# A change to a kernel

A Trainium2 kernel in raw Bass. Each change is traced through the code before it is run; then its result is given, and at the end why.

## The inputs

From the reference program:

~~~python
D_MODEL = 1024
BATCH = 1
SEQ = 256
DEPTH = 2
HEAD_DIM = 64
N_HEADS_A = 8
N_HEADS_B = 8
N_KV_B = 2
GQA_GROUP = N_HEADS_B // N_KV_B
DILATED_BRANCHES = ((128, 1), (512, 4), (2048, 16))
SWA_WINDOW = 128
BLK = 128
ROPE_THETA = 10000.0
D_FF = 3584
N_EXPERTS = 8
TOP_K = 2
RMS_EPS = 1e-5
WIDTH_A = N_HEADS_A * HEAD_DIM
WIDTH_B = N_HEADS_B * HEAD_DIM
KV_WIDTH_B = N_KV_B * HEAD_DIM
MIX_WIDTH = WIDTH_A + WIDTH_B
IN_SIZES = (WIDTH_A, WIDTH_A, WIDTH_A, WIDTH_B, KV_WIDTH_B, KV_WIDTH_B)
IN_WIDTH = sum(IN_SIZES)
IN_SPLITS = tuple(int(c) for c in np.cumsum(IN_SIZES)[:-1])
N_DENSE = (DEPTH + 1) // 2
N_MOE = DEPTH // 2
DEPTH_2 = 1
CTX_LEN = 256
GRID_W = 64
N_HEADS = 8
D_ATTN = N_HEADS * 2 * HEAD_DIM
D_HYENA = D_MODEL
SHORT_CONV = 3
FILTER_EMB = 33
FILTER_ORDER = 64
DECAY_TARGET = 1e-2
FAST_DECAY_PCT = 0.3
SLOW_DECAY_PCT = 1.5
D_FF_2 = 2816
Q_BLOCK = 128
N_MOD = 9
N_PROJ = 3 * D_HYENA + 3 * D_ATTN + 2 * D_MODEL
EPS = 1e-6
_drawn_inputs = setup_inputs
def setup_inputs(seed=0):
    out = dict(first_inputs(seed))
    for name, value in second_inputs(seed + 1).items():
        if name != "x":
            out[name + "_2"] = value
    return out
def setup_inputs(seed=0):
    import zlib
    import numpy as np
    out = dict(_drawn_inputs(seed))
    spreads = {}
    factors = {'mix_norm_a': 3.757,
     'mix_norm_b': 3.913,
     'sinks': 4.783,
     'ffn_norm': 3.191,
     'final_norm': 2.795,
     'b_ada_2': 3.733,
     'norm_g_2': 4.8,
     'hy_conv_b_2': 36.881,
     'filt_b1_2': 4.479,
     'filt_b2_2': 4.377,
     'filt_b3_2': 3.135,
     'filt_freq_2': 8.0,
     'lambda_k1_2': 24.632,
     'subln_g_2': 64.0,
     'lambda_q2_2': 3.835,
     'lambda_k2_2': 6.613}
    for name, (base, spread) in spreads.items():
        noise = np.random.default_rng([zlib.crc32(name.encode()), seed]).standard_normal(out[name].shape)
        drawn = base * np.exp(spread * noise) if base else spread * noise
        out[name] = jnp.asarray(drawn.astype(out[name].dtype))
    for name, factor in factors.items():
        out[name] = (out[name] * factor).astype(out[name].dtype)
    return out
~~~

## The kernel

This version passes the check below. Parts that the changes do not touch are left out, as marked.

~~~python
import math
from contextlib import ExitStack
import numpy as np
import concourse.bass as bass
from concourse import mybir
F32 = mybir.dt.float32
F32R = mybir.dt.float32r
I32 = mybir.dt.int32
U32 = mybir.dt.uint32
ALU = mybir.AluOpType
ACT = mybir.ActivationFunctionType
X = mybir.AxisListType.X
P = 128
SEQ = 256
D = 1024
KC = D // P
TILES = SEQ // P
HD = 64
THETA = 10000.0
FF = 3584
FF2 = 2816
NE = 8
QKV = 2304
BW = 512
FB = 256
NB1 = FF // FB
NB2 = FF2 // FB
NADA = 9 * D // BW
SCALE = HD ** -0.5
LAM_INIT = 0.8 - 0.6 * math.exp(-0.3 * 0)
NEG = -1.0e30
MAGIC = 1.5 * 2.0 ** 23
C1, C2 = 6.28125, float(np.float32(2 * math.pi - 6.28125))
# ... lines 34 to 39 stand in the diff
    parts["ident"] = np.eye(P)
    parts["ones"] = np.ones((P, P))
    i = np.arange(L)[:, None]
    j = np.arange(L)[None, :]
# ... lines 44 to 52 left out
    parts["inv"] = np.broadcast_to(inv, (P, HD // 2))
    sel = np.zeros((P, 2 * P))
    sel[0::32, :P] = 1
    sel[1::32, P:] = 1
# ... lines 57 to 62 stand in the diff
    inv2 = np.float32(THETA) ** (-np.arange(0, half, 2, dtype=np.float32) / np.float32(half))
    t = np.arange(L)
    ang = np.stack([(t // 64).astype(np.float32)[:, None] * inv2, (t % 64).astype(np.float32)[:, None] * inv2], 1)
# ... lines 66 to 71 left out
    tt = t[:, None]
# ... lines 73 to 109 left out
def build(nc, t, out, AT1, N1, AT2, N2):
    ctx = ExitStack()
    with ctx:
        def sb(name, shape, dt=F32):
            return ctx.enter_context(nc.sbuf_tensor(name, shape, dt))
        def sem(name):
            return ctx.enter_context(nc.semaphore(name))
        x = sb("x", [P, TILES, D])
        cs = sb("cs", [P, TILES, D])
        with nc.sbuf_tensor("hTR", [P, KC, SEQ], F32R) as hTR:
            pass
        hT = sb("hT", [P, KC, SEQ])
        with nc.sbuf_tensor("hcTR", [P, KC, SEQ], F32R) as hcTR:
            pass
        hcT = sb("hcT", [P, KC, SEQ])
        with nc.sbuf_tensor("xnR", [P, TILES, D], F32R) as xnR:
            pass
        xn = sb("xn", [P, TILES, D])
        with nc.sbuf_tensor("ringL", [P, 2, KC, BW], F32R) as ringL:
            pass
        ringA = sb("ringA", [P, 2, KC, BW])
        with nc.sbuf_tensor("ringH", [P, 2, KC // 2, BW], F32R) as ringH:
# ... lines 132 to 153 left out
        small = sb("small", [P, 512])
        idx8 = sb("idx8", [P, TILES, 8], U32)
        gates = sb("gates", [P, NE, TILES])
        slots = sb("slots", [P, NE, TILES])
# ... lines 158 to 163 stand in the diff
        with nc.sbuf_tensor("arenaR", [P, AR_N], F32R) as arenaR:
            pass
        with nc.sbuf_tensor("xs", [P, 2, KC, SEQ], F32R) as xs:
# ... lines 167 to 174 left out
        def ar(off, *shape):
            n = int(np.prod(shape))
            assert off + n <= AR_N, (off, n)
            v = arena[:, off:off + n]
            if len(shape) == 1:
                return v
            if len(shape) == 2:
                return v.rearrange("p (a b) -> p a b", a=shape[0])
            return v.rearrange("p (a b c) -> p a b c", a=shape[0], b=shape[1])
# ... lines 184 to 197 left out
        by_rows = lambda v: v.rearrange("p k n -> p (k n)").rearrange("p (q n) -> p q n", q=FB // P)
        def down_home(p, b):
# ... lines 200 to 209 stand in the diff
        sgW, hhW = (hT[:, k:k + 4, :].rearrange("p k n -> p (k n)").rearrange("p (t n) -> p t n", t=TILES) for k in (0, 4))
        KF = ar(0, 5, D)
        c2 = ar(5120, N2)
# ... lines 213 to 233 left out
        split_c = [xnR[:, :, :].rearrange("p t n -> p (t n)").rearrange("p (k n) -> p k n", k=KC), hcTR]
# ... lines 235 to 248 left out
        ps = ctx.enter_context(nc.psum_tensor("ps", [P, 8, 512], F32))
        def k1(name):
            o, n = AT1[name]
            return c1[:, o:o + n]
# ... lines 253 to 255 left out
        ident = k1("ident")
        ones = k1("ones")
        ident_in, consts_in, vecs_in, ctx_in, rows_in, pos_in = (sem(n) for n in ("ident_in", "consts_in", "vecs_in", "ctx_in", "rows_in", "pos_in"))
# ... lines 259 to 268 left out
        x_ready, x_tile, eps_ready = sem("x_ready"), sem("x_tile"), sem("eps_ready")
        pn_std, pn_xn, pn_tp, pn_hi, pn_lo = (sem(n) for n in ("pn_std", "pn_xn", "pn_tp", "pn_hi", "pn_lo"))
        nrm_std, nrm_xn, nt_tp, nt_act, nt_dve = (sem(n) for n in ("nrm_std", "nrm_xn", "nt_tp", "nt_act", "nt_dve"))
        pj_act, pj_dve = sem("pj_act"), sem("pj_dve")
        silu_done, h_ready, tp_done, hdT_ready, down_done, acc_free = (sem(n) for n in ("silu_done", "h_ready", "tp_done", "hdT_ready", "down_done", "acc_free"))
# ... lines 274 to 276 left out
        xs_high, xs_split, xr_high, xr_split, xg_high, xg_split = (sem(n) for n in ("xs_high", "xs_split", "xr_high", "xr_split", "xg_high", "xg_split"))
        gcol_ready = sem("gcol_ready")
        rope_ready, qt_tp, qt_act, qt_dve = (sem(n) for n in ("rope_ready", "qt_tp", "qt_act", "qt_dve"))
# ... lines 280 to 288 stand in the diff
        lam_ready, sl_sq, sl_std = sem("lam_ready"), sem("sl_sq"), sem("sl_std")
# ... lines 290 to 296 stand in the diff
        out_done = sem("out_done")
        a, b, s, f, ja, jd, q, xc = 0, 0, 0, 0, 0, 0, 0, 0
        ph = {}
# ... lines 300 to 359 left out
        XR = {n: i + 1 for i, n in enumerate(["out0", "dense", "out1", "moe", "final", "ff0c", "ff0x"])}
        SQ = {n: i + 1 for i, n in enumerate(["ff0c", "final", "ff0c_out", "mixc", "ff0x_out", "mixx"])}
        PN, at = {}, dict(std=0, xn=0, tp=0, hi=0, lo=0)
# ... lines 363 to 384 left out
        def pairs(eng, nb, first=0, straight=False):
            lo, hi = first // 2, nb // 2
# ... lines 387 to 398 left out
        def blocks(eng, nb, body, head=1):
# ... lines 400 to 412 left out
        def ffn_count(p, T, e, i, u, tt, back=0):
            return e * (2 * p["nb"]) + i * 4 + (2 * u + (tt + 1) * (2 // T) - 2 * back + p["s"])
        def thru(p, T, e, i, u, tt, back=0):
# ... lines 416 to 428 left out
            def done(self, ins):
                ins.then_inc(self.sm, 1)
                self.n += 1
                self.eng.wait_ge(self.sm, self.n)
# ... lines 433 to 459 left out
                def A(n, i, u):
                    a0 = p["a"] + u
                    for h in range(2):
                        if isinstance(i, int) and i == 0 and a0 - 2 not in SPLIT:
                            half_free(a0, h)
                        else:
                            sp.wait_ge(A_split, e * (2 * nb) + i * 4 + (2 * (p["q"] + u) - 3 + h))
                        sl = slice(4 * h, 4 * h + 4)
                        sp.dma_start(ringA[:, a0 % 2, sl, 0:FB], w2d(wg)[:, sl, bass.ds(n * FB, FB)]).then_inc(A_full[a0 % 2][h], 16)
                        sp.dma_start(ringA[:, a0 % 2, sl, FB:BW], w2d(wu)[:, sl, bass.ds(n * FB, FB)]).then_inc(A_full[a0 % 2][h], 16)
# ... lines 470 to 500 left out
                def A(e, i, u):
                    a0 = p["a"] + u
                    for h in range(2):
                        if isinstance(e, int) and e == 0 and isinstance(i, int) and i == 0:
                            half_free(a0, h)
                        else:
                            sp.wait_ge(A_split, e * (2 * nb) + i * 4 + (2 * (p["q"] + u) - 3 + h))
                        sl = slice(4 * h, 4 * h + 4)
                        sp.dma_start(ringA[:, a0 % 2, sl, :], w2d((wg, wu)[u](e))[:, sl, bass.ds(i * BW, BW)]).then_inc(A_full[a0 % 2][h], 16)
# ... lines 510 to 616 left out
        def _(pe):
            mm = nc.tensor.matmul
            tr = nc.tensor.transpose
            def idle_products(n):
                for _ in range(n):
                    mm(ps[:, 0, :], ident, c1[:, 0:BW], start=True, stop=True)
# ... lines 623 to 637 left out
            def turn_rows(nm, tt, hf):
                p = PN[nm]
                pe.wait_ge(pn_xn, p["xn"] + (2 * hf + tt if p["mixed"] else tt) + 1)
                for j in range(4):
                    last = tr(ps[:, rows_bank(nm, tt, hf), j * P:(j + 1) * P], tokens(nm)[:, tt, (4 * hf + j) * P:(4 * hf + j + 1) * P], ident)
                last.then_inc(pn_tp, 1)
# ... lines 644 to 787 left out
            moe = ph["moe"]
            def gate_or_up(e, i, u, h, T, lhs, ready, rows_split_):
                for tt in range(T):
                    bank = u if T == 1 else 2 * u + tt
# ... lines 792 to 826 left out
            def down_part(e, i, u, T, weights=None, qs=range(2)):
                first = isinstance(i, int) and i == 0 and u == 0
# ... lines 829 to 850 left out
            def gather_first():
                pe.wait_ge(sel_ready, 1)
                for half in range(2):
                    for k in range(4):
                        for tt in range(TILES):
                            o = (4 * half + k) * P
                            last = mm(ps[:, 6 + half, k * P:(k + 1) * P], xn[:, tt, o:o + P], sel[:, tt, :], start=tt == 0, stop=tt == TILES - 1)
# ... lines 858 to 895 stand in the diff
                    if not u and not lead:
                        turn_pair(e, i - 1)
                    gate_or_up(e, i, u, 1, 1, lambda l, tt, k: xgs[:, l, k, :], 2 * e + 1, xg_split)
# ... lines 899 to 905 stand in the diff
                        down_part(e, i, 1, 1, last_home)
# ... lines 907 to 911 left out
            def spread_row(n, bank=1):
# ... lines 913 to 921 left out
                else:
                    for q, (g, who) in enumerate(GATE_OF[m]):
                        pe.wait_ge(spread_copied, units_before(n) + q)
                        mm(ps[:, bank, :], k1("pick")[:, who * P:(who + 1) * P], arow[:, n % 2, :], start=True, stop=True).then_inc(spread, 1)
# ... lines 926 to 939 left out
            def heads(l):
                def head(h):
# ... lines 942 to 945 left out
                def turn_heads(c):
                    pe.wait_ge(rope_ready, 3 * l + (1 if c < 8 else 2 if c < 12 else 3))
                    before = c // 2 - 1 if c < 8 else 3 if c < 10 else c // 2
# ... lines 949 to 1068 left out
            before, c0 = k1("before"), 2 * NE
# ... lines 1070 to 1074 left out
            last.then_inc(slot_mm, 1)
            spread_row(16, 5)
            spread_row(17, 4)
            pe.wait_ge(most_ready, 2)
            with pe.If(pe.value_load(most[0:1, 0:1], min_val=0, max_val=SEQ) < CAP + 1):
                gather_first()
                expert(0)
# ... lines 1082 to 1105 stand in the diff
                a0 = p["a"] + q // 2
                if q >= 2:
# ... lines 1108 to 1115 left out
            def filter_layer(j):
# ... lines 1117 to 1120 left out
                mm(ps[0:64, 2, 0:SEQ], flt[0:kk, 64 * j:64 * j + 64], rhs, start=True, stop=True).then_inc(f_mm, 1)
# ... lines 1122 to 1266 left out
            def gates_part(n):
                p, tile, half = ph["gt2"], n // 2, n % 2
                tt, bank = tile % 2, 1 + 2 * (tile % 2)
# ... lines 1270 to 1342 left out
        def _(pool):
            G = nc.gpsimd
            ch = Chain(pool, pool_step)
            ch.done(G.memset(blank, 0.0))
# ... lines 1347 to 1352 stand in the diff
                last = G.tensor_tensor(modT[:, j, :, :], modT[:, j, :, :], vcol[:, 2, 8 * m:8 * m + 8].unsqueeze(2).broadcast_to([P, KC, 2]), ALU.add)
            ch.done(last)
            for j in range(3):
                for who in range(2):
                    ch.done(G.tensor_scalar(adaS[:, j, who, :], modT[:, 2 * j + 1, :, who], 1.0, None, ALU.add))
# ... lines 1358 to 1368 stand in the diff
                pool.dma_start(vec_row, t["b_ada_2"][bias * D:(bias + 1) * D].partition_broadcast(P)).then_inc(gain_in, 16)
                pool.wait_ge(gain_in, 32 * w + 16)
# ... lines 1371 to 1378 left out
                pool.sem_inc(mods_ready, 1)
        @block.scalar
        def _(act):
# ... lines 1382 to 1462 left out
            def feed(p, T, e=0, ahead=False, head=1, leads=True, drains=True, before=None, within=None, split_rows=None, early=False):
# ... lines 1464 to 1556 left out
            def down_high(e, i, u, dst=None, back=1):
# ... lines 1558 to 1563 left out
                A(Bs[:, :, 0, :] if dst is None else dst, ringB[:, b0 % 2, :, :], ACT.Copy).then_inc(B_high, 1)
# ... lines 1565 to 1577 left out
            def context_high(h):
                act.wait_ge(nt_act, 4 * (call["ff0c"] + 1))
                act.wait_ge(nt_dve, 4 * (call["ff0c"] + 1))
                A(split_c[0][:, 4 * h:4 * h + 4, :], hcT[:, 4 * h:4 * h + 4, :], ACT.Copy).then_inc(xs_high, 1)
            def rows_part(e, h):
# ... lines 1583 to 1591 stand in the diff
                    if n == 0 and final:
                        act.wait_ge(gathered, 2 * NE)
                    if n in (0, 1) and final:
# ... lines 1595 to 1597 left out
                def body(i, u, last):
# ... lines 1599 to 1604 left out
                    if last and final:
# ... lines 1606 to 1608 left out
                        act.wait_ge(tile_done, e * (2 * NB1) + nxt[0] * 4 + TILES_THROUGH[ph["moe"]["a"] - 1])
# ... lines 1610 to 1639 left out
            def mod_cols(j, who):
                return lambda k: adaS[:, j, who, k:k + 1], lambda k: modT[:, 2 * j, k, who:who + 1]
# ... lines 1642 to 1770 left out
            act.wait_ge(most_ready, 2)
# ... lines 1772 to 1778 left out
            with act.Else():
                act.wait_ge(pn_lo, PN["ffn1"]["lo"] + 2)
# ... lines 1781 to 1787 left out
            def acc_squares(nm, *turned):
                act.wait_ge(*turned)
# ... lines 1790 to 1812 stand in the diff
                    nc.scalar.preload_act_table(ACT.Silu)
            def context_end(n):
                if n == 1:
# ... lines 1816 to 1822 stand in the diff
            stats(call["mixx"], [(x_ready, XR["ff0x"])], lambda tt: x[:, tt, :], eps=1e-6)
            def context_out(q):
                n, tt = q // 2, q % 2
                act.wait_ge(tile_done, ph["kvc"]["td"] + q + 1)
                A((Vc if n < 2 else Kc)[:, tt, (n % 2) * BW:(n % 2 + 1) * BW], ps[:, tt, :], ACT.Copy).then_inc(pj_act, 1)
# ... lines 1828 to 1830 left out
            def filter_decay(tt):
                if tt:
                    act.wait_ge(f_h, tt)
                A(decay, k2("absdelta"), ACT.Exp, scale=k2("negt")[:, tt:tt + 1]).then_inc(f_dec, 1)
# ... lines 1835 to 1899 left out
            def weigh(n):
# ... lines 1901 to 1903 left out
                for m in range(2):
                    last = A(E2[:, n % 2, m, :], ps[:, 4 + 2 * (n % 2) + m, :], ACT.Exp, bias=small[:, 400 + 2 * (n % 2) + m:401 + 2 * (n % 2) + m],
                             scale=SCALE, accum_out=small[:, 404 + 2 * (n % 2) + m:405 + 2 * (n % 2) + m])
# ... lines 1907 to 1998 left out
        def _(dve):
# ... lines 2000 to 2079 left out
            def feed(p, T, e=0, ahead=False, head=1, leads=True, drains=True, after=None, within=None, split_rows=None, settles=True, early=False):
                nb = p["nb"]
                def hidden(i, u):
                    for tt in range(T):
                        buf = tt if T == 2 else u
                        dve.wait_ge(hd_high, ffn_count(p, T, e, i, u, tt))
                        flat = lambda v: v.rearrange("p a b -> p (a b)")
                        V.tensor_tensor(flat(hds[:, buf, 1, :, :]), ps[:, 2 + tt, 0:FB], f32(flat(hds[:, buf, 0, :, :])), ALU.subtract).then_inc(hdT_ready, 2 // T)
                def body(i, u, last):
                    if not (leads and isinstance(i, int) and i == 0 and u == 0):
                        hidden(*((i, 0) if u else (i - 1, 1)))
                    if within and isinstance(i, int):
                        within(2 * i + u)
                    nxt = (i + 1, 0) if u else (i, 1)
                    if early and isinstance(i, int) and i == 0 and u == 0:
                        dve.wait_ge(A_high, 2 * (p["q"] + 1) + 1)
                        V.tensor_tensor(Bs[:, :, 1, :], by_rows(ringA[:, (p["a"] + 1) % 2, 0:4, :]), f32(Bs[:, :, 0, :]), ALU.subtract).then_inc(A_split, 1)
                    elif not last or ahead:
                        A_parts(p, e, *nxt, 0)
                    if last and split_rows:
                        split_rows(0)
                    if last and drains:
                        dve.wait_ge(B_high, e * nb + i * 2 + (p["b"] + u + 1))
                        hi, lo = down_home(p, p["b"] + u)
                        V.tensor_tensor(lo, ringB[:, (p["b"] + u) % 2, :, :], f32(hi), ALU.subtract).then_inc(B_low, 1)
                    for tt in range(T):
                        buf = tt if T == 2 else u
                        dve.wait_ge(silu_done, ffn_count(p, T, e, i, u, tt))
                        v = ffn_count(p, T, e, i, u, tt, 3 - T)
                        if started(v):
                            dve.wait_ge(tp_done, v)
                        V.tensor_tensor(hh[:, buf, :], sg[:, buf, :], ps[:, buf, FB:BW], ALU.mult).then_inc(h_ready, 2 // T)
                    if not last or ahead:
                        A_parts(p, e, *nxt, 1)
                    if last and split_rows:
                        split_rows(1)
                    if last and drains:
                        hidden(i, u)
                    else:
                        dve.wait_ge(B_high, e * nb + i * 2 + (p["b"] + u + 1))
                        V.tensor_tensor(Bs[:, :, 1, :], ringB[:, (p["b"] + u) % 2, :, :], f32(Bs[:, :, 0, :]), ALU.subtract).then_inc(B_low, 1)
                    if after and isinstance(i, int):
                        after(2 * i + u)
                blocks(dve, nb, body, head)
                if drains and settles:
                    dve.wait_ge(down_done, e * (2 * nb) + (p["s"] + 2 * nb))
            def unit_low(e, i, u, h):
                A_parts(ph["moe"], e, i, u, h)
            def part_low(e, i, u, T, bank=2):
                flat = lambda v: v.rearrange("p a b -> p (a b)")
                for tt in range(T):
                    buf = u if T == 1 else tt
                    dve.wait_ge(hd_high, ffn_count(ph["moe"], T, e, i, u, tt))
                    V.tensor_tensor(flat(hds[:, buf, 1, :, :]), ps[:, bank if T == 1 else tt, 0:FB], f32(flat(hds[:, buf, 0, :, :])), ALU.subtract).then_inc(hdT_ready, 2 // T)
            def pair_low(e, i):
                dve.wait_ge(hd_high, ffn_count(ph["moe"], 1, e, i, 1, 0))
                V.tensor_tensor(hds[:, :, 1, :, :], ps[:, 2, :].rearrange("p (u q c) -> p u q c", u=2, q=2), f32(hds[:, :, 0, :, :]), ALU.subtract).then_inc(hdT_ready, 4)
            def gate_times_up(e, i, T):
                p = ph["moe"]
                for tt in range(T):
# ... lines 2140 to 2144 left out
                    flat = lambda w: w[:, :, :].rearrange("p u n -> p (u n)")
                    V.tensor_tensor(flat(hh) if T == 1 else hhW[:, tt, :], flat(sg) if T == 1 else sgW[:, tt, :], ps[:, 1 if T == 1 else 2 + tt, :], ALU.mult).then_inc(h_ready, 4 // T)
            def down_low(e, i, u, dst=None):
                p = ph["moe"]
                dve.wait_ge(B_high, e * NB1 + i * 2 + (p["b"] + u + 1))
                hi, lo = (Bs[:, :, 0, :], Bs[:, :, 1, :]) if dst is None else dst
# ... lines 2151 to 2168 stand in the diff
                    last = V.scalar_tensor_tensor(at[:, tt, :], k1("iota")[:, 0:NE], float(P), slots[:, :, tt], ALU.mult, ALU.add)
                last.then_inc(placed, 1)
                dve.wait_ge(placed, 1)
                for j in range(2 * TILES):
                    last = V.scalar_tensor_tensor(hit[:, j, :], k1("iota")[:, 0:NE], ixf[:, j % 2, j // 2:j // 2 + 1], at[:, j % 2, :], ALU.is_equal, ALU.mult)
                last.then_inc(placed, 1)
                dve.wait_ge(placed, 2)
# ... lines 2176 to 2191 stand in the diff
            def expert(e):
                first, final = isinstance(e, int) and e == 0, isinstance(e, int) and e == NE - 1
# ... lines 2194 to 2220 stand in the diff
                        part_low(e, i, 0, 1)
# ... lines 2222 to 2228 stand in the diff
                    if last and not final:
                        rows_part(e + 1, 0)
# ... lines 2231 to 2241 left out
                blocks(dve, NB1, body, 3)
                if final:
                    dve.wait_ge(down_done, e * (2 * NB1) + (ph["moe"]["s"] + 2 * NB1))
# ... lines 2245 to 2257 stand in the diff
                ch.done(V.reciprocal(rr[:, 0:2], std[:, 0:2]))
                for tt in range(TILES):
                    last = V.scalar_tensor_tensor(xn[:, tt, :], src(tt), rr[:, tt:tt + 1], gateG[:, g, :], ALU.mult, ALU.mult)
                if signal:
                    last.then_inc(acc_free, 1)
                    dve.wait_ge(acc_free, signal)
                else:
                    ch.done(last)
                V.tensor_tensor(stream[:, :, :], stream[:, :, :], xn[:, :, :], ALU.add).then_inc(x_ready, 1)
# ... lines 2267 to 2288 left out
            def mod_cols(j, who):
                return dict(scale=lambda k: adaS[:, j, who, k:k + 1], bias=lambda k: modT[:, 2 * j, k, who:who + 1])
# ... lines 2291 to 2305 left out
            for l in range(2):
# ... lines 2307 to 2358 left out
                kind = lambda g: "dil" if g < 2 else "win"
# ... lines 2360 to 2470 left out
                V.tensor_scalar(small[:, 320:328], k1("iota")[:, 0:NE], ixf[:, tt, 0:1], small[:, 310 + tt:311 + tt], ALU.is_equal, ALU.mult)
                ch.done(V.tensor_scalar(small[:, 328:336], k1("iota")[:, 0:NE], ixf[:, tt, 1:2], small[:, 312 + tt:313 + tt], ALU.is_equal, ALU.mult))
                ch.done(V.tensor_tensor(gates[:, :, tt], small[:, 320:328], small[:, 328:336], ALU.add))
                ch.done(V.tensor_scalar(chosen[:, tt, :], k1("iota")[:, 0:NE], ixf[:, tt, 0:1], None, ALU.is_equal))
                ch.done(V.scalar_tensor_tensor(chosen[:, tt, :], k1("iota")[:, 0:NE], ixf[:, tt, 1:2], chosen[:, tt, :], ALU.is_equal, ALU.add))
            dve.sem_inc(rt_ready, 1)
            dve.wait_ge(slot_mm, 1)
# ... lines 2478 to 2481 left out
            V.tensor_reduce(small[:, 344:345], ps[:, 0, c0 + 2 * NE:c0 + 3 * NE], X, ALU.max).then_inc(most_ready, 1)
            dve.wait_ge(most_ready, 1)
            V.tensor_copy(most[:, :], small[:, 344:345]).then_inc(most_ready, 1)
            dve.wait_ge(most_ready, 2)
# ... lines 2486 to 2492 stand in the diff
                    rows_part(0, h)
                unit_low(0, 0, 0, 1)
                expert(0)
# ... lines 2496 to 2504 stand in the diff
                    def body(i, u, last):
                        nxt = (i + 1, 0) if u else (i, 1)
# ... lines 2507 to 2517 left out
                    dve.wait_ge(down_done, e * (2 * NB1) + (p["s"] + 2 * NB1))
                    dve.wait_ge(acc_free, e + 1)
                    V.tensor_copy(gcol, gates[:, bass.ds(e, 1), :].rearrange("p o t -> p (o t)")).then_inc(gcol_ready, 1)
# ... lines 2521 to 2523 left out
                    last.then_inc(acc_free, 1)
# ... lines 2525 to 2529 left out
                all_tokens(NE - 1)
# ... lines 2531 to 2556 stand in the diff
            def context_end(n):
                if n == 0:
                    post("ff0c_out", acc, 1, cs, ph["ff0c"]["f"] + 1)
# ... lines 2560 to 2566 stand in the diff
            dve.wait_ge(x_ready, XR["ff0x"])
            norm(call["mixx"], "mixx", x, dst=hT, **mod_cols(1, 0))
            wait((c2_in, 16), (filt_in, 16 * 7))
            fa, fk, fr = flt[0:64, 512:768], flt[0:64, 768:1024], decay[0:64, 0:256]
            for j in range(3):
# ... lines 2572 to 2574 left out
                dve.sem_inc(f_arg, 1)
            nf = k2("notfirst")
            for tt in range(TILES):
# ... lines 2578 to 2581 left out
                if tt:
                    V.tensor_tensor(decay, hs[:, 1, :], hd[:, 1, :], ALU.add).then_inc(f_h, 1)
                    V.tensor_tensor(ha[:, 1, :], hs[:, 1, :], hd[:, 1, :], ALU.subtract).then_inc(f_h, 1)
# ... lines 2585 to 2780 left out
                    last = V.tensor_scalar(hT[:, j, tt * P:(tt + 1) * P], ps[:, 2 * tt, j * P:(j + 1) * P], cols["scale"](j), cols["bias"](j), ALU.mult, ALU.add)
# ... lines 2782 to 2835 left out
~~~

## The check

Each version is built for the chip and then run in the instruction-level simulator with its race detector on. The run must end, and the outputs must be finite and agree with the reference within bounds. A version can fail by a data race, a semaphore race, a deadlock, NaN or inf, wrong values, a read of memory that it has not written, or a refusal by the build. The simulator fills memory that was never written with NaN and refuses most reads of bytes that still belong to an earlier tile.

## Change 1, to the kernel above

~~~diff
--- before.py
+++ after.py
@@ -34,6 +34,8 @@
 C3 = float(2 * math.pi - C1 - C2)
 PI_IN = 3.1415925
 CAP = P
+SKIP = 2 * SEQ
+NROWS = 2 * SKIP + P
 def shape_constants():
     L = SEQ
     parts = {}
@@ -57,6 +59,7 @@
     parts["pick"] = sel
     parts["iota"] = np.broadcast_to(np.arange(P), (P, P))
     parts["before"] = np.triu(np.ones((P, P)), 1)
+    parts["row"] = np.arange(P)[:, None] + P * np.arange(2 * TILES)[None, :]
     first = {k: v for k, v in parts.items()}
     parts = {}
     half = HD // 2
@@ -158,6 +161,10 @@
         most = sb("most", [P, 1], I32)
         place = sb("place", [P, 2 * TILES], U32)
         taken = nc.dram_tensor("taken", ((NE + 1) * P, D), F32, kind="Internal").ap()
+        results = nc.dram_tensor("results", (NROWS, D), F32, kind="Internal").ap()
+        owner = nc.dram_tensor("owner", ((NE + 1) * P, 2), U32, kind="Internal").ap()
+        mine = sb("mine", [P, 2 * TILES, 2], U32)
+        slot_of = sb("slot_of", [P, NE + 1, 2], U32)
         AR_N = 18688
         with nc.sbuf_tensor("arena", [P, AR_N], F32) as arena:
             pass
@@ -200,10 +207,9 @@
             return by_rows(xs[:, 0, :, :] if p["name"] == "ff0x" else hTR[:, :, :]), by_rows(ringH[:, b % 2, :, :])
         last_home = [by_rows(As[:, 1, r, :, :]) for r in range(2)]
         xgT = ar(0, KC, P)
-        ye = arenaR[:, 1024:1024 + D], hTR[:, 0:4, :].rearrange("p k n -> p (k n)")
+        ye = ar(1024, D)
         sel = ar(2048, TILES, P)
-        selg = ar(2304, TILES, P)
-        selT = arenaR[:, 2560:2560 + TILES * P].rearrange("p (t s) -> p t s", t=TILES)
+        returned = hT[:, :, :].rearrange("p k n -> p (k n)"), ar(0, TILES * D)
         chosen = ar(2816, TILES, NE)
         xrow = xn[:, 0, :]
         blank = ar(18192, 256)
@@ -280,9 +286,10 @@
         sc_done, nm_ready, e_ready, p_ready = (sem(n) for n in ("sc_done", "nm_ready", "e_ready", "p_ready"))
         pt_done, pt_act, pt_dve, pv_done, o_done = (sem(n) for n in ("pt_done", "pt_act", "pt_dve", "pv_done", "o_done"))
         rt_done, rt_ready, rt_exp = sem("rt_done"), sem("rt_ready"), sem("rt_exp")
-        slot_mm, most_ready, col_ready, sel_ready, selg_ready = (sem(n) for n in ("slot_mm", "most_ready", "col_ready", "sel_ready", "selg_ready"))
+        slot_mm, most_ready, col_ready, sel_ready = (sem(n) for n in ("slot_mm", "most_ready", "col_ready", "sel_ready"))
         cleared, placed, put, rows_back = (sem(n) for n in ("cleared", "placed", "put", "rows_back"))
-        gathered, xg_ready, selg_tp, selgT_ready, mixed_back, added = (sem(n) for n in ("gathered", "xg_ready", "selg_tp", "selgT_ready", "mixed_back", "added"))
+        gathered, xg_ready, named, unnamed, gcol_kept, scattered = (sem(n) for n in ("gathered", "xg_ready", "named", "unnamed", "gcol_kept", "scattered"))
+        results_in = [sem(f"results_in{c}") for c in range(2)]
         f_mm, f_arg, f_sin, f_dec, f_h = (sem(n) for n in ("f_mm", "f_arg", "f_sin", "f_dec", "f_h"))
         k_mm, k_copied, rn_mm, rn_read = sem("k_mm"), sem("k_copied"), sem("rn_mm"), sem("rn_read")
         z_used, ut_tp, ut_copied, u_mm, y_ready, i_mm, i_used = (sem(n) for n in ("z_used", "ut_tp", "ut_copied", "u_mm", "y_ready", "i_mm", "i_used"))
@@ -290,7 +297,6 @@
         s2_mm, s2_max, s2_exp, s2_p, s2_tp, s2_pt, s2_pv, s2_o = (sem(n) for n in ("s2_mm", "s2_max", "s2_exp", "s2_p", "s2_tp", "s2_pt", "s2_pv", "s2_o"))
         gates_open = sem("gates_open")
         y_mixed = sem("y_mixed")
-        y_high = sem("y_high")
         xh_high, xh_low, z_first, i_lin, u_high, u_split = (sem(n) for n in ("xh_high", "xh_low", "z_first", "i_lin", "u_high", "u_split"))
         o_scaled, ot_tp, ot_hi, ot_lo = (sem(n) for n in ("o_scaled", "ot_tp", "ot_hi", "ot_lo"))
         wo_std, x_mixed, pn_plain, fin_std, x_out, gated, acc_half, squared = (sem(n) for n in ("wo_std", "x_mixed", "pn_plain", "fin_std", "x_out", "gated", "acc_half", "squared"))
@@ -858,38 +864,17 @@
                     last.then_inc(gathered, 1)
             def turn_taken(e):
                 pe.wait_ge(rows_back, 16 * e)
-                if not isinstance(e, int) or e >= 2:
-                    pe.wait_ge(added, 2 * e - 2)
+                pe.wait_ge(xg_ready, 2 * e)
                 for half in range(2):
                     for k in range(4):
                         o = (4 * half + k) * P
                         last = tr(ps[:, 6 + half, k * P:(k + 1) * P], xrow[:, o:o + P], ident)
                     last.then_inc(gathered, 1)
-            def scatter(e, tt):
-                if tt == 0:
-                    pe.wait_ge(acc_free, e + (moe["f"] + 1))
-                    if not isinstance(e, int) or e < NE - 1:
-                        pe.wait_ge(xg_ready, 2 * e + 4)
-                final = isinstance(e, int) and e == NE - 1
-                if final != bool(tt):
-                    pe.wait_ge(added, 2 * e + tt)
-                bank = 2 if final and tt else 6
-                for half in range(2):
-                    for q in range(2):
-                        last = mm(ps[:, bank + half, :], selT[:, tt, :], ye[q][:, half * 512:(half + 1) * 512], start=q == 0, stop=q == 1)
-                last.then_inc(mixed_back, 1)
             def expert(e):
                 first, final = isinstance(e, int) and e == 0, isinstance(e, int) and e == NE - 1
                 def after(n):
-                    if n in (2, 3) and not first:
-                        scatter(e - 1, n - 2)
-                    if n == NB1 - 2:
-                        pe.wait_ge(selg_ready, e + 1)
-                        for tt in range(TILES):
-                            last = tr(ps[:, 3, tt * P:(tt + 1) * P], selg[:, tt, :], ident)
-                        last.then_inc(selg_tp, 1)
-                        if not final:
-                            turn_taken(e + 1)
+                    if n == NB1 - 2 and not final:
+                        turn_taken(e + 1)
                 def body(i, u, last):
                     lead = first and isinstance(i, int) and i == 0
                     gate_or_up(e, i, u, 0, 1, lambda l, tt, k: xgs[:, l, k, :], 2 * e + 1, xg_split)
@@ -899,7 +884,6 @@
                     if last and final:
                         down_part(e, i - 1, u, 1, qs=(0,))
                         turn_part(e, i, 0, 1)
-                        pe.wait_ge(selgT_ready, e + 1)
                         turn_part(e, i, 1, 1, 3, False)
                         down_part(e, i - 1, u, 1, qs=(1,))
                         down_part(e, i, 0, 1, down_home(moe, moe["b"]))
@@ -1082,24 +1066,19 @@
                 with pe.Fori(1, NE - 1) as e:
                     expert(e)
                 expert(NE - 1)
-                idle_products(2)
-                for tt in range(TILES):
-                    scatter(NE - 1, tt)
             with pe.Else():
                 with pe.Fori(0, NE - 1) as e:
                     all_tokens(e)
                 all_tokens(NE - 1)
             def x_rows(n):
-                if n in (1, 2):
+                if n in (2, 3):
                     for hf in range(2):
-                        turn_rows("ff0x", n - 1, hf)
+                        turn_rows("ff0x", n - 2, hf)
             def x_rows_out(n):
-                if n == 1:
-                    pe.wait_ge(x_ready, XR["moe"])
-                if n in (2, 3):
-                    pe.wait_ge(pn_hi, PN["ff0x"]["hi"] + n - 1)
-                    pe.wait_ge(pn_lo, PN["ff0x"]["lo"] + n - 1)
-            feed(ph["ff0c"], lambda l, tt, k: split_c[l][:, k, tt * P:(tt + 1) * P], 2, ready=2 * ph["ff0c"]["xc"] + 1, xsm=xs_split, head=2, drains=False, after=x_rows, turns_free=x_rows_out)
+                if n in (3, 4):
+                    pe.wait_ge(pn_hi, PN["ff0x"]["hi"] + n - 2)
+                    pe.wait_ge(pn_lo, PN["ff0x"]["lo"] + n - 2)
+            feed(ph["ff0c"], lambda l, tt, k: split_c[l][:, k, tt * P:(tt + 1) * P], 2, ready=2 * ph["ff0c"]["xc"] + 1, xsm=xs_split, head=3, drains=False, after=x_rows, turns_free=x_rows_out)
             feed(ph["ff0x"], lambda l, tt, k: split_x[l][:, k, tt * P:(tt + 1) * P], 2, ready=2 * ph["ff0x"]["xc"] + 1, xsm=xs_split, leads=False)
             def context_tile(q):
                 p, tt = ph["kvc"], q % 2
@@ -1347,6 +1326,12 @@
             pool.wait_ge(o_done, 4)
             for g in range(NE + 1):
                 pool.dma_start(taken[g * P:(g + 1) * P, :].rearrange("p (a b) -> p a b", a=4), blank.unsqueeze(1).broadcast_to([P, 4, 256])).then_inc(cleared, 16)
+            for g in range(2 * TILES):
+                pool.dma_start(results[g * P:(g + 1) * P, :].rearrange("p (a b) -> p a b", a=4), blank.unsqueeze(1).broadcast_to([P, 4, 256])).then_inc(cleared, 16)
+            pool.wait_ge(consts_in, 16)
+            ch.done(G.memset(slot_of[:, :, :].bitcast(F32), 0.0))
+            ch.done(G.tensor_scalar(slot_of[:, :, 0], k1("row")[:, 0:1].broadcast_to([P, NE + 1]), float(2 * SKIP), None, ALU.add))
+            pool.dma_start(owner.rearrange("(e s) c -> s e c", s=P), slot_of[:, :, :]).then_inc(unnamed, 16)
             pool.wait_ge(vt_copied, 1)
             pool.wait_ge(spread_copied, units_before(16))
             for m, j in COL_OF.items():
@@ -1358,11 +1343,23 @@
                     last = G.tensor_tensor(adaS[:, j, who, :], adaS[:, j, who, :], vcol[:, 0, 48 + 16 * j:56 + 16 * j], ALU.mult)
                 ch.done(last)
             pool.sem_inc(mods_ready, 1)
-            pool.wait_ge(cleared, 16 * (NE + 1))
+            pool.wait_ge(cleared, 16 * (NE + 1 + 2 * TILES))
             pool.wait_ge(pn_xn, PN["ffn1"]["xn"] + 2)
-            pool.wait_ge(placed, 4)
+            pool.wait_ge(placed, 6)
             for j in range(2 * TILES):
                 pool.indirect_dma_start(out=taken[:, :], out_offset=bass.IndirectOffsetOnAxis(ap=place[:, j:j + 1], axis=0), in_=xn[:, j % 2, :], in_offset=None).then_inc(put, 16)
+            pool.wait_ge(unnamed, 16)
+            for j in range(2 * TILES):
+                pool.indirect_dma_start(out=owner[:, :], out_offset=bass.IndirectOffsetOnAxis(ap=place[:, j:j + 1], axis=0), in_=mine[:, j, :], in_offset=None).then_inc(named, 16)
+            pool.wait_ge(named, 16 * 2 * TILES)
+            pool.dma_start(slot_of[:, :, :], owner.rearrange("(e s) c -> s e c", s=P)).then_inc(scattered, 16)
+            pool.wait_ge(scattered, 16)
+            for e in range(NE):
+                pool.wait_ge(acc_free, ph["moe"]["f"] + e + 1)
+                pool.indirect_dma_start(out=results[:, :], out_offset=bass.IndirectOffsetOnAxis(ap=slot_of[:, e, 0:1], axis=0), in_=ye, in_offset=None).then_inc(scattered, 16)
+            pool.wait_ge(scattered, 16 * (NE + 1))
+            for choice in range(2):
+                pool.dma_start(returned[choice].rearrange("p (t n) -> p t n", t=TILES), results[choice * SEQ:(choice + 1) * SEQ, :].rearrange("(t p) n -> p t n", p=P)).then_inc(results_in[choice], 16)
             pool.wait_ge(spread_copied, units_before(NADA))
             pool.wait_ge(pn_lo, PN["ff0x"]["lo"] + 2)
             for w, (gain, bias, rows_, fac) in enumerate(((1, 2, (0, 1), 0.5), (3, 5, (2,), 1.0), (5, 8, (3,), 0.5))):
@@ -1583,9 +1580,11 @@
                 act.wait_ge(xg_ready, 2 * e + (h + 1))
                 A(xgs[:, 0, 4 * h:4 * h + 4, :], xgT[:, 4 * h:4 * h + 4, :], ACT.Copy).then_inc(xg_high, 1)
             def keep_y(e):
+                act.wait_ge(scattered, 16 * e + 16)
+                A(small[:, 354:355], slot_of[:, bass.ds(e, 1), 1].bitcast(F32), ACT.Copy).then_inc(gcol_kept, 1)
+                act.wait_ge(gcol_kept, e + 1)
                 act.wait_ge(down_done, e * (2 * NB1) + (ph["moe"]["s"] + 2 * NB1))
-                act.wait_ge(selgT_ready, e + 1)
-                A(ye[0], ps[:, 4:6, :].rearrange("p a b -> p (a b)"), ACT.Copy, scale=small[:, 354:355]).then_inc(y_high, 1)
+                A(ye, ps[:, 4:6, :].rearrange("p a b -> p (a b)"), ACT.Copy, scale=small[:, 354:355]).then_inc(acc_free, 1)
             def expert(e):
                 first, final = isinstance(e, int) and e == 0, isinstance(e, int) and e == NE - 1
                 def before(n):
@@ -1790,23 +1789,23 @@
                 act.wait_ge(down_done, ph[nm]["s"] + 2 * NB2)
                 squares(lambda tt: ps[:, 4 + 2 * tt:6 + 2 * tt, :].rearrange("p a b -> p (a b)"), 1, 1e-6)
             def x_rows(n):
-                if n == 1:
+                if n == 2:
                     act.wait_ge(x_ready, XR["moe"])
                     squares(lambda tt: x[:, tt, :], 1, 1e-5, lambda tt, q: x_tok[:, tt, :])
-                if n in (2, 3):
-                    tt = n - 2
+                if n in (3, 4):
+                    tt = n - 3
                     scale, shift = mod_cols(0, 0)
                     act.wait_ge(pn_tp, PN["ff0x"]["tp"] + 2 * tt + 1)
                     for j in range(4):
                         last = A(hT[:, j, tt * P:(tt + 1) * P], ps[:, 2, j * P:(j + 1) * P], ACT.Identity, scale=scale(j), bias=shift(j))
                     last.then_inc(pn_hi, 1)
-                if n == 3:
+                if n == 4:
                     act.wait_ge(pn_hi, PN["ff0x"]["hi"] + 2)
                     act.wait_ge(pn_lo, PN["ff0x"]["lo"] + 2)
                     for h in range(2):
                         A(split_x[0][:, 4 * h:4 * h + 4, :], hT[:, 4 * h:4 * h + 4, :], ACT.Copy).then_inc(xs_high, 1)
             def x_stats(n):
-                if n == 1:
+                if n == 2:
                     for tt in range(TILES):
                         tile_stats("ff0x", tt, x, [(x_ready, XR["final"])])
                         tile_root(tt, tt + 1, D, 1e-6)
@@ -1816,7 +1815,7 @@
                     acc_squares("ff0c", pn_tp, PN["ff0x"]["tp"] + 4)
                 if n == 2:
                     stats(call["mixc"], [(x_ready, XR["ff0c"])], lambda tt: cs[:, tt, :], eps=1e-6)
-            feed(ph["ff0c"], 2, ahead=True, head=2, drains=False, before=x_rows, within=x_stats)
+            feed(ph["ff0c"], 2, ahead=True, head=3, drains=False, before=x_rows, within=x_stats)
             feed(ph["ff0x"], 2, head=2, leads=False, before=context_end)
             chunks(call["mixc"], *mod_cols(1, 1), hcT)
             acc_squares("ff0x", nt_tp, 8 * (call["mixc"] + 1))
@@ -2151,18 +2150,13 @@
                 V.tensor_tensor(lo, ringB[:, (p["b"] + u) % 2, :, :], f32(hi), ALU.subtract).then_inc(B_low, 1)
             def acc(tt):
                 return ps[:, 4 + 2 * tt:6 + 2 * tt, :].rearrange("p a b -> p (a b)")
-            def one_hot(e, n, gated):
-                flat = lambda v: v[:, bass.ds(e, 1), :].rearrange("p o t -> p (o t)")
-                pcol, gcol = (small[:, 346:348], small[:, 348:350]) if gated else (small[:, 350:352], small[:, 352:354])
-                V.tensor_copy(pcol, flat(slots))
-                V.tensor_copy(gcol, flat(gates)).then_inc(col_ready, 1)
-                dve.wait_ge(col_ready, n)
+            def first_selection():
+                pcol = small[:, 350:352]
+                V.tensor_copy(pcol, slots[:, 0, :]).then_inc(col_ready, 1)
+                dve.wait_ge(col_ready, 1)
                 for tt in range(TILES):
-                    if gated:
-                        last = V.tensor_scalar(selg[:, tt, :], k1("iota"), pcol[:, tt:tt + 1], gcol[:, tt:tt + 1], ALU.is_equal, ALU.mult)
-                    else:
-                        last = V.tensor_scalar(sel[:, tt, :], k1("iota"), pcol[:, tt:tt + 1], None, ALU.is_equal)
-                last.then_inc(selg_ready if gated else sel_ready, 1)
+                    last = V.tensor_scalar(sel[:, tt, :], k1("iota"), pcol[:, tt:tt + 1], None, ALU.is_equal)
+                last.then_inc(sel_ready, 1)
             def places():
                 at, hit, to = small[:, 400:416].rearrange("p (t e) -> p t e", t=TILES), small[:, 416:448].rearrange("p (j e) -> p j e", j=2 * TILES), small[:, 448:452]
                 for tt in range(TILES):
@@ -2176,16 +2170,15 @@
                 V.tensor_reduce(to, hit, X, ALU.add).then_inc(placed, 1)
                 dve.wait_ge(placed, 3)
                 V.tensor_copy(place[:, :], to).then_inc(placed, 1)
+                V.tensor_copy(mine[:, :, 1].bitcast(F32), small[:, 310:314])
+                V.tensor_scalar(small[:, 452:453], small[:, 344:345], float(CAP), float(SKIP), ALU.is_gt, ALU.mult).then_inc(placed, 1)
+                dve.wait_ge(placed, 5)
+                V.tensor_scalar(mine[:, :, 0], k1("row"), small[:, 452:453], None, ALU.add).then_inc(placed, 1)
             def dispatch(e):
                 for half in range(2):
                     dve.wait_ge(gathered, 2 * e + (half + 1))
                     g = vcol[:, 0, 24 + 4 * half:28 + 4 * half].unsqueeze(2).broadcast_to([P, 4, P])
                     V.tensor_tensor(xgT[:, 4 * half:4 * half + 4, :], ps[:, 6 + half, :].rearrange("p (k s) -> p k s", k=4), g, ALU.mult).then_inc(xg_ready, 1)
-            def add(e, tt):
-                dve.wait_ge(mixed_back, 2 * e + (tt + 1))
-                b = 2 if tt and isinstance(e, int) and e == NE - 1 else 6
-                V.tensor_tensor(x[:, tt, :], x[:, tt, :], ps[:, b:b + 2, :].rearrange("p a b -> p (a b)"), ALU.add).then_inc(added, 1)
-                dve.wait_ge(added, 2 * e + (tt + 1))
             def rows_part(e, h):
                 dve.wait_ge(xg_high, 2 * e + (h + 1))
                 V.tensor_tensor(xgs[:, 1, 4 * h:4 * h + 4, :], xgT[:, 4 * h:4 * h + 4, :], f32(xgs[:, 0, 4 * h:4 * h + 4, :]), ALU.subtract).then_inc(xg_split, 1)
@@ -2194,27 +2187,15 @@
                 def after(n):
                     if n in (0, 1) and final:
                         context_low(n)
-                    if n == 2 and not first:
-                        add(e - 1, 0)
                     if n == 3 and first:
                         places()
-                    if n == 4:
-                        if not first:
-                            dve.wait_ge(selg_tp, e)
-                        one_hot(e, e + 2, True)
                     if n == NB1 - 2 and not final:
                         dispatch(e + 1)
                 def body(i, u, last):
                     lead = first and isinstance(i, int) and i == 0
                     nxt = (i + 1, 0) if u else (i, 1)
-                    if isinstance(i, int) and i == 1 and u == 0 and not first:
-                        y_low(e - 1)
-                    if last:
-                        gate_sums(e)
                     if not u and not lead:
                         pair_low(e, i - 1)
-                    if isinstance(i, int) and i == 2 and u == 0 and not first:
-                        add(e - 1, 1)
                     if last and final:
                         gate_times_up(e, i, 1)
                         down_low(e, i, 0, down_home(ph["moe"], ph["moe"]["b"]))
@@ -2222,7 +2203,6 @@
                         down_low(e, i, 1, last_home)
                         part_low(e, i, 1, 1, 3)
                         unit_low(e, *nxt, 0)
-                        y_low(e)
                         unit_low(e, *nxt, 1)
                         return
                     unit_low(e, *nxt, 0)
@@ -2245,13 +2225,6 @@
             def context_low(h):
                 dve.wait_ge(xs_high, 2 * ph["ff0c"]["xc"] + h + 1)
                 V.tensor_tensor(hcTR[:, 4 * h:4 * h + 4, :], hcT[:, 4 * h:4 * h + 4, :], f32(split_c[0][:, 4 * h:4 * h + 4, :]), ALU.subtract).then_inc(xs_split, 1)
-            def gate_sums(e):
-                dve.wait_ge(selg_tp, e + 1)
-                V.tensor_reduce(small[:, 354:355], ps[:, 3, 0:TILES * P], X, ALU.add)
-                V.tensor_scalar(selT[:, :, :].rearrange("p a b -> p (a b)"), ps[:, 3, 0:TILES * P], 0.0, None, ALU.is_gt).then_inc(selgT_ready, 1)
-            def y_low(e):
-                dve.wait_ge(y_high, e + 1)
-                V.scalar_tensor_tensor(ye[1], ps[:, 4:6, :].rearrange("p a b -> p (a b)"), small[:, 354:355], f32(ye[0]), ALU.mult, ALU.subtract).then_inc(acc_free, 1)
             def post(name, src, g, stream, signal):
                 dve.wait_ge(nrm_std, SQ[name])
                 dve.wait_ge(mods_ready, 4)
@@ -2486,7 +2459,7 @@
             p = ph["moe"]
             gcol = small[:, 340:342]
             with dve.If(dve.value_load(most[0:1, 0:1], min_val=0, max_val=SEQ) < CAP + 1):
-                one_hot(0, 1, False)
+                first_selection()
                 unit_low(0, 0, 0, 0)
                 dispatch(0)
                 for h in range(2):
@@ -2496,9 +2469,6 @@
                 with dve.Fori(1, NE - 1) as e:
                     expert(e)
                 expert(NE - 1)
-                for tt in range(TILES):
-                    add(NE - 1, tt)
-                dve.wait_ge(added, TILES * NE)
             with dve.Else():
                 places()
                 def all_tokens(e):
@@ -2531,26 +2501,33 @@
                 dve.wait_ge(acc_free, 1 + NE)
                 for h in range(2):
                     context_low(h)
-            dve.sem_inc(x_ready, 1)
             def x_rows(n):
                 if n == 0:
+                    for choice in range(2):
+                        dve.wait_ge(results_in[choice], 16)
+                        last = V.tensor_tensor(flat_x, flat_x, returned[choice], ALU.add)
+                        if choice == 0:
+                            ch.done(last)
+                    last.then_inc(x_ready, 1)
+                if n == 1:
                     dve.wait_ge(nrm_std, SQ["final"])
                     ch.done(V.reciprocal(rr[:, 0:2], std[:, 0:2]))
                     for tt in range(TILES):
                         last = V.scalar_tensor_tensor(x[:, tt, :], x[:, tt, :], rr[:, tt:tt + 1], fnrow[:, :], ALU.mult, ALU.mult)
                     last.then_inc(x_ready, 1)
-                if n in (1, 2):
-                    tt, m = n - 1, mod_cols(0, 0)
+                if n in (2, 3):
+                    tt, m = n - 2, mod_cols(0, 0)
                     dve.wait_ge(pn_tp, PN["ff0x"]["tp"] + 2 * tt + 2)
                     for j in range(4):
                         last = V.tensor_scalar(hT[:, 4 + j, tt * P:(tt + 1) * P], ps[:, 3, j * P:(j + 1) * P], m["scale"](4 + j), m["bias"](4 + j), ALU.mult, ALU.add)
                     last.then_inc(pn_lo, 1)
-                if n == 3:
+                if n == 4:
                     for h in range(2):
                         dve.wait_ge(xs_high, 2 * ph["ff0x"]["xc"] + h + 1)
                         V.tensor_tensor(hTR[:, 4 * h:4 * h + 4, :], hT[:, 4 * h:4 * h + 4, :], f32(split_x[0][:, 4 * h:4 * h + 4, :]), ALU.subtract).then_inc(xs_split, 1)
+            flat_x = x[:, :, :].rearrange("p t n -> p (t n)")
             def x_scale(n):
-                if n == 1:
+                if n == 2:
                     dve.wait_ge(x_ready, XR["final"])
                     for tt in range(TILES):
                         tile_scale("ff0x", tt, x, tt + 1)
@@ -2560,7 +2537,7 @@
                 if n == 1:
                     dve.wait_ge(x_ready, XR["ff0c"])
                     scaled("mixc", cs)
-            feed(ph["ff0c"], 2, ahead=True, head=2, drains=False, after=x_rows, within=x_scale)
+            feed(ph["ff0c"], 2, ahead=True, head=3, drains=False, after=x_rows, within=x_scale)
             feed(ph["ff0x"], 2, head=2, leads=False, after=context_end)
             chunks(call["mixc"], dst=hcT, **mod_cols(1, 1))
             post("ff0x_out", acc, 0, x, ph["ff0x"]["f"] + 1)
~~~

### Trace

1. The hunks, in order.
- Constants: `SKIP`=512, `NROWS`=1152, and a const part `row` of [128,4].
- Memory: DRAM `results` and `owner`, SBUF `mine` (32 B) and `slot_of` (72 B).
- Homes: `ye` becomes `ar(1024, D)`; `selg`/`selT` go; `returned` is hT and arena 0..2047.
- Semaphores: those of the selection/add path are removed; `named`, `unnamed`, `gcol_kept`, `scattered`, `results_in` are new.
- PE: `turn_taken` waits on `xg_ready`; scatter matmuls (banks 6, 7, 2, 3), selg transposes (bank 3) and idle products go; `x_rows` moves one n later, `head=3`.
- Pool: clears results, builds owner, names, scatters, loads back.
- ACT: `keep_y` takes the gate from `slot_of` and increments `acc_free`.
- DVE: `first_selection`, longer `places`, no `add`/`y_low`, and `x_rows(0)` adds the results.

2. Are the row numbers right? `row[p,j]` = p+128j. In `places`, j%2 is the tile and j//2 the choice, so j=3 gives 384+p = choice 1, tile 1. The readback takes `results[choice*SEQ:...]` as `(t p)`: 256+128+p, the same row. The gates are `small[:, 310:314]`: 310+tt is choice 0 and 312+tt choice 1, hence 310+j. They agree.

3. Can an offset leave a DRAM tensor? Unclaimed slots hold 1024+s, at most 1151, below 1152. A claimed row is at most 511, or 1023 with SKIP added when the maximum count exceeds 128. `place` is at most 7*128+255=1151 for an over-full expert, and `owner` has 1152 rows. In bounds. Indices within one DMA are distinct: claimed rows are unique per (token, choice), and dummies per partition.

4. Does the naming see finished data? DVE: `place` raises `placed` to 4. The copy into `mine[:,:,1]` has no increment, but the following tensor_scalar on DVE's strict FIFO queue raises it to 5; DVE waits for 5, writes `mine[:,:,0]` and raises it to 6. Pool waits for 6. The [P,1] scalar at 452 is protected by that wait for 5, the case the Trainium skill's VectorE page warns about. Closed.

5. Owner round trip: memset, `ch.done`; tensor_scalar on column 0, `ch.done`; DMA to owner raises `unnamed` to 16, waited before the indirect writes; four of those give `named`=64, waited; then `slot_of` is loaded and `scattered`=16 waited. Column 1 defaults to 0.0 bits, so an unclaimed slot has gate 0. The Trainium skill's DMA page orders dependent DMAs only by a completed semaphore, and each edge has one. Pool reads `k1("row")` after `consts_in` 16.

6. Are `results` written before being read? Rows 0..511 are cleared by four DMAs; Pool waits `cleared` 16*13=208, nine taken blocks plus four. Rows above 511 are never read back. The clears read `blank` longer than before; whether a later arena user reaches 18192..18447 before then is in left-out lines, with no printed conflict.

7. Expert loop. e=0: ACT waits `scattered` 16 (slots loaded), copies the gate and waits `gcol_kept` 1, then `down_done`, writes ye and increments `acc_free` to f+1. Pool waits f+1 and scatters: `scattered` 32. e=3: ACT waits 64, meaning scatters 0..2 finished, so ye is not overwritten under a read. e=7: waits 128, then the last scatter gives 144=16*9, exactly Pool's final wait. Only one scatter is ever in flight, so dummy rows are ordered too and no partial counts mix.

8. Can `keep_y(0)` hang? Pool needs `placed` 6, from DVE `after(3)` in expert 0, which needs no result of `keep_y`. Pool's `mods_ready` increment precedes these waits. `pn_lo` of ff0x is awaited only after the readback, and readback needs only expert 7. No cycle.

9. Is `acc_free` now a race between incrementers? f is 1, as the Else path waits `e + 1` and `1 + NE`. ACT makes 2..9. DVE's next increment is in `post("ff0c_out")`, after `x_rows(0)` waited for `results_in`, which follows all eight. Ordered. Banks 4 and 5 were read by ACT and DVE; now only ACT reads them, and its increment rides on that read.

10. Banks 6, 7. `turn_taken(1)` waits `xg_ready` 2, both halves of `dispatch(0)`; `turn_taken(7)` waits 14. In ff0c, tile 1's accumulator uses these banks. The removed wait on `XR["moe"]` protected the adds from PSUM, which no longer exist. The last read is `dispatch(7)`, and PE consumed its split rows through `xg_split` before its products. Bank 3's removed wait protected `gate_sums`, also gone. `idle_products` wrote only bank 0.

11. `returned` overwrites hT, the alias of hTR, which is `down_home` for the final expert. PE read it before `down_done`; ACT waited on that before `acc_free`, and Pool waited on `acc_free`. Arena 0..1023 is xgT, whose two readers signalled through xg_high/xg_split before the same products; 1024..2047 is ye, read by scatters completed at 144. ff0c's rows sit in xnR and hcTR, so they are elsewhere. The next writer of hT needs `pn_tp`, which follows the added x. Closed.

12. The shifted x pipeline. DVE `after(0)`: adds choice 0, `ch.done`, adds choice 1, raising `x_ready` to XR moe=4. ACT `before(2)` squares x; DVE `after(1)` scales it, giving 5; both `within(2)` continue; PE `after(2)`/`after(3)` transpose. `turns_free` at 3 and 4 waits for +1 and +2. ACT drains at before 3, 4; DVE at after 2, 3; splitting is at n=4. Every consumer moved by one except the add, placed one step earlier. n=4 means i=2, which `head=3` makes a Python int; NB2=11 has enough blocks. `flat_x` is bound before `feed` calls the closure.

13. Else path: results 0..511 stay zero because named rows are shifted by 512, so x gains zeros; the eight scatters meet DVE's `acc_free` counts. With 512 assignments over eight experts the average is 64, so this path is unlikely unless routing is heavily skewed.

14. Operands: GpSimd touches only SBUF; ACT takes a [P,1] scale as before; bitcasts keep four-byte elements. SBUF growth is about 120 bytes before padding; the total cannot be formed.

15. Weighing: no printed fault remains. The riskiest access is Pool's readback into hT and arena 0..2047 while ff0c starts; `pool.wait_ge(scattered, 16 * (NE + 1))` closes it. The residue is the longer life of `blank` and left-out arena homes. The forecast is a pass.

Verdict before the run: it passes the check (chance of passing: 77 in 100).

### Result

The version passed the check. It also gave the right result on a Trainium2 chip.

## Why change 1 passed

A near version failed with a semaphore race:

~~~text
SemaphoreRace: DVE (I-14736) waits for semaphore $196 results_in >= 16, which can be met by Pool (I-9967) (incremented it to 16) and also by Pool (I-9968) (incremented it to 32): on hardware the wait may pass after either.
~~~

From that version to this one:

~~~diff
--- before.py
+++ after.py
@@ -289,5 +289,6 @@
         slot_mm, most_ready, col_ready, sel_ready = (sem(n) for n in ("slot_mm", "most_ready", "col_ready", "sel_ready"))
         cleared, placed, put, rows_back = (sem(n) for n in ("cleared", "placed", "put", "rows_back"))
-        gathered, xg_ready, named, unnamed, gcol_kept, scattered, results_in = (sem(n) for n in ("gathered", "xg_ready", "named", "unnamed", "gcol_kept", "scattered", "results_in"))
+        gathered, xg_ready, named, unnamed, gcol_kept, scattered = (sem(n) for n in ("gathered", "xg_ready", "named", "unnamed", "gcol_kept", "scattered"))
+        results_in = [sem(f"results_in{c}") for c in range(2)]
         f_mm, f_arg, f_sin, f_dec, f_h = (sem(n) for n in ("f_mm", "f_arg", "f_sin", "f_dec", "f_h"))
         k_mm, k_copied, rn_mm, rn_read = sem("k_mm"), sem("k_copied"), sem("rn_mm"), sem("rn_read")
@@ -1359,5 +1360,5 @@
             pool.wait_ge(scattered, 16 * (NE + 1))
             for choice in range(2):
-                pool.dma_start(returned[choice].rearrange("p (t n) -> p t n", t=TILES), results[choice * SEQ:(choice + 1) * SEQ, :].rearrange("(t p) n -> p t n", p=P)).then_inc(results_in, 16)
+                pool.dma_start(returned[choice].rearrange("p (t n) -> p t n", t=TILES), results[choice * SEQ:(choice + 1) * SEQ, :].rearrange("(t p) n -> p t n", p=P)).then_inc(results_in[choice], 16)
             pool.wait_ge(spread_copied, units_before(NADA))
             pool.wait_ge(pn_lo, PN["ff0x"]["lo"] + 2)
@@ -2504,5 +2505,5 @@
                 if n == 0:
                     for choice in range(2):
-                        dve.wait_ge(results_in, 16 * (choice + 1))
+                        dve.wait_ge(results_in[choice], 16)
                         last = V.tensor_tensor(flat_x, flat_x, returned[choice], ALU.add)
                         if choice == 0:
~~~

The easiest place to break is the readback. Pool issues two DMAs from `results` back to back, one per choice, with no wait between them, while DVE adds choice 0 before it waits for choice 1. The line that keeps this right is `results_in = [sem(f"results_in{c}") for c in range(2)]`, with `.then_inc(results_in[choice], 16)` and `dve.wait_ge(results_in[choice], 16)`: each wait can be met by one DMA alone.

In the near version both DMAs incremented one semaphore, and DVE waited for 16 and then 32. The message names that first wait: 16 "can be met by" either Pool DMA. The rule comes from the message and from the Trainium skill's DMA page: a DMA's increments arrive from engines that finish independently, so two DMAs in flight on one semaphore can fill the count before the first has landed. DVE could then add bytes of `returned[0]` that had not arrived.

The shared counters that remain are safe in the code. `cleared` (208) and `named` (64) are waited only at their full totals. For `scattered`, in the branch that calls `keep_y`, ACT's `act.wait_ge(scattered, 16 * e + 16)` holds back the next `acc_free`, so only one scatter is in flight. In the Else branch the printed DVE lines raise `acc_free` without waiting for `scattered`, and Pool waits for it after the scatters only at the full total, 144. `acc_free` before each scatter and `scattered` at 144 before the readback keep `ye` and `hT` safe to overwrite.

The trace in hindsight. The forecast was right. Steps 7 and 11 decided it: one scatter in flight, 144 reached before the readback. No step examined the `results_in` pair, the exact place where the near version failed; step 12 passes over the two adds without their waits.

Step 3 is false in "Indices within one DMA are distinct" for the owner writes when an expert is over-full: expert 0's slot 128 and expert 1's slot 0 are both row 128. It is harmless to x there, because `SKIP` sends those rows to 512 and above.

Step 7's "Only one scatter is ever in flight" is too wide: it rests on `keep_y`. In the Else branch no printed wait holds one scatter until the previous one has completed, so several may be in flight; they write only rows from 512 up, which are never read back.

Step 6 on `blank`, step 9's value of f, step 12's block handling and step 13's `acc_free` counts lean partly on left-out lines. The passing run settles the doubts about `blank` and the arena for the branch it took; which branch that was is not printed.

To carry over. When a change issues several DMAs without a wait between them and a consumer waits for each in turn, check that each has its own semaphore; a shared one is sound only for a wait on the full total or when each DMA that the wait does not count is held until that wait has passed or until the DMAs it counts have completed.
